# A change to a kernel

A Trainium2 kernel in raw Bass. Each change is traced through the code before it is run; then its result is given, and at the end why.

## The inputs

From the reference program:

~~~python
D_MODEL = 1024
BATCH = 1
SEQ = 512
DEPTH = 2
GRID_W = 64
CTX_LEN = 256
EPS = 1e-6
ADA_CHUNKS = 6
MLA_HEADS = 4
MLA_NOPE = 64
MLA_ROPE = 32
MLA_QK = MLA_NOPE + MLA_ROPE
MLA_V = 64
MLA_Q_LORA = 192
MLA_KV_LORA = 128
ROPE_THETA = 10000.0
Q_BLOCK = 128
GDN_HEADS = 4
GDN_DK = 128
GDN_DV = 128
GDN_CONV = 3
GDN_CHUNK = 64
POOL_WINDOWS = (2, 4, 8, 16)
POOL_GROUP = 64
POOL_WIDTH = POOL_GROUP * len(POOL_WINDOWS)
D_MIX = MLA_HEADS * MLA_V + GDN_HEADS * GDN_DV + POOL_WIDTH
N_EXPERTS = 16
EC_CAPACITY_FACTOR = 2
D_EXPERT = 512
IN_SPLITS = (MLA_Q_LORA, MLA_KV_LORA, MLA_ROPE,
             GDN_HEADS * GDN_DK, GDN_HEADS * GDN_DK, GDN_HEADS * GDN_DV, GDN_HEADS * GDN_DV,
             2 * GDN_HEADS, 2 * GDN_HEADS, POOL_WIDTH)
IN_COLS = sum(IN_SPLITS)
kernel_name = "hybrid_mla_gdn_pool_ecmoe_dit"
~~~

The reference program's inputs, by name, type and shape:

~~~text
x: float32 [1, 512, 1024]
c: float32 [1, 1024]
ctx: float32 [1, 256, 1024]
c_ctx: float32 [1024]
ada_w: float32 [2, 1024, 6144]
ada_b: float32 [2, 6144]
norm1_g: float32 [2, 1024]
norm2_g: float32 [2, 1024]
w_in: float32 [2, 1024, 2672]
mla_q_a_norm: float32 [2, 192]
mla_w_uq: float32 [2, 192, 384]
mla_kv_a_norm: float32 [2, 128]
mla_w_ukv: float32 [2, 128, 512]
mla_q_norm: float32 [2, 96]
mla_k_norm: float32 [2, 96]
gdn_conv_w: float32 [2, 3, 1536]
gdn_a_log: float32 [2, 2, 4]
gdn_dt_bias: float32 [2, 2, 4]
gdn_norm_g: float32 [2, 128]
pool_w: float32 [2, 4, 64, 64]
pool_scale: float32 [2, 256]
w_out: float32 [2, 1024, 1024]
moe_router: float32 [2, 1024, 16]
moe_w_gate: float32 [2, 16, 1024, 512]
moe_w_up: float32 [2, 16, 1024, 512]
moe_w_down: float32 [2, 16, 512, 1024]
~~~

## The kernel

This version passes the check below. Parts that the changes do not touch are left out, as marked.

~~~python
from contextlib import ExitStack
import numpy as np
import concourse.bass as bass
from concourse import mybir
F32 = mybir.dt.float32
ALU = mybir.AluOpType
ACT = mybir.ActivationFunctionType
AX = mybir.AxisListType
P = 128
D = 1024
KD = D // P
CTX = 256
# ... lines 13 to 24 left out
GH = 4
# ... lines 26 to 36 left out
LEVELS = 7
HALF = P // 2
# ... lines 39 to 58 left out
SLOT_COLS = 256
# ... lines 60 to 64 left out
IN_LOADS = [("pool", OFF[9], OFF[10]), ("qlkv", 0, SLOT_COLS), ("kvr", SLOT_COLS, OFF[3])]
IN_LOADS += [("qkv%d" % j, OFF[3] + 256 * j, OFF[3] + 256 * (j + 1)) for j in range(6)]
IN_LOADS += [("z%d" % j, OFF[6] + 256 * j, OFF[6] + 256 * (j + 1)) for j in range(2)]
def shape_constants():
    s = np.arange(P)
    out = {"k_ident": np.eye(P, dtype=np.float32)}
    out["k_tri"] = np.stack([s[:, None] <= s[None, :], s[:, None] >= s[None, :]], 1).astype(np.float32)
    lev = np.zeros((P, 2, LEVELS, HALF), np.float32)
    half = HALF * (s // HALF)[:, None] + np.arange(HALF)[None, :]
    for n in range(LEVELS - 1):
        b = 1 << n
        same = (s[:, None] // (2 * b)) == (half // (2 * b))
        low_row, low_col = (s[:, None] // b) % 2 == 0, (half // b) % 2 == 0
        lev[:, 0, n] = same & ~low_row & low_col
        lev[:, 1, n] = same & low_row & ~low_col
    lev[:, :, LEVELS - 1] = (s[:, None] == half)[:, None, :]
    out["k_lev"] = lev
# ... lines 82 to 103 left out
def build_program(nc, A, out):
    ctx = ExitStack()
    with ctx:
# ... lines 107 to 112 left out
        ring = sb("ring", [P, SLOTS, KD * SLOT_COLS])
        big = sb("big", [P, 12 * T])
        sz = sb("sz", [P, 4 * T])
        dT = sb("dT", [P, 2, T])
# ... lines 117 to 120 left out
        lev = sb("lev", [P, 2, LEVELS, HALF])
        wbuf = sb("wbuf", [P, 2 * GH * HALF])
# ... lines 123 to 140 left out
        psum = ctx.enter_context(nc.psum_tensor("psum", [P, BANKS, 512], F32))
# ... lines 142 to 144 left out
        def at(t, first, shape):
            n = int(np.prod(shape))
            v = t[:, first:first + n]
            if len(shape) == 2:
                return v.rearrange("p (a b) -> p a b", a=shape[0])
            if len(shape) == 3:
                return v.rearrange("p (a b c) -> p a b c", a=shape[0], b=shape[1])
            if len(shape) == 4:
                return v.rearrange("p (a b c d) -> p a b c d", a=shape[0], b=shape[1], c=shape[2])
            return v
# ... lines 155 to 169 left out
        rtrow = dT[0:N_EXP, :, :].rearrange("p c t -> p (c t)")[:, 2 * SLOT_COLS:2 * SLOT_COLS + T]
# ... lines 171 to 189 left out
        gEB = [at(arena, (10 + d) * G1, (GH, P)) for d in range(2)]
        gV = [at(arena, (12 + d) * G1, (GH, P)) for d in range(2)]
        gK = [at(arena, (14 + d) * G1, (GH, P)) for d in range(2)]
        gKD = [at(arena, (16 + d) * G1, (GH, P)) for d in range(2)]
        lent = ring[:, LENT:SLOTS, :].rearrange("p s c -> p (s c)")
        gX = at(lent, 0, (2, GH, P))
# ... lines 196 to 201 stand in the diff
        gZ = at(wbuf, 0, (GH, HALF))
        eye = lev[:, 0, LEVELS - 1, :]
        szT = at(sz, 0, (4, T))
        arow = dT[:, :, :].rearrange("p c t -> p (c t)")[:, 0:2 * SLOT_COLS].rearrange("p (a c) -> p a c", a=2)
        hrow = at(big, 0, (NT, D))
        n_slot = KD * SLOT_COLS
# ... lines 208 to 210 left out
        places = [at(big, NT * D, (KD, SLOT_COLS)), xT[:, :, 0:CTX], at(sz, 0, (2, D)), at(arena, 7 * T, (2, D)),
                  at(big, CT * D, (2, D)), at(big, CT * D + n_slot, (2, D))]
        assert CTX == SLOT_COLS and NT * D + n_slot <= 12 * T
# ... lines 214 to 217 left out
        tkw = dT[0:CTX_ROW + N_EXP, :, :].rearrange("p c t -> p (c t)")[:, 2 * SLOT_COLS:2 * SLOT_COLS + SEQ]
# ... lines 219 to 291 left out
        def product_ready(eng, key, i=None):
            b, n, per = where[key]
            eng.wait_ge(bank_full[b], plus(n + 1, per, i))
            return psum[:, b, :]
        def read_out(ins, key):
            ins.then_inc(bank_free[where[key][0]], 1)
        def evacuated(eng, key, i=None):
            b, n, per = where[key]
            eng.wait_ge(bank_free[b], plus(n + 1, per, i))
# ... lines 301 to 342 left out
        def _(pe):
            held = []
            def claim(key):
                while turn[0] % BANKS in held:
                    turn[0] += 1
                b = turn[0] % BANKS
                turn[0] += 1
                if uses[b]:
                    pe.wait_ge(bank_free[b], uses[b])
                where[key] = (b, uses[b], 0)
                uses[b] += 1
                return psum[:, b, :]
            def done(ins, key):
                ins.then_inc(bank_full[where[key][0]], 1)
# ... lines 357 to 369 left out
            def stay_warm(n):
# ... lines 371 to 376 left out
                for _ in range(n):
                    pe.matmul(psum[:, b, :], lhsT=lev[:, 0, 0:2, :], rhs=lev[:, 0:2, 0:4, :], start=True, stop=True)
            def sum_over_partitions(l, which, sqs, sqd):
# ... lines 380 to 382 left out
                lat = claim(("ss", l, which, 1))
                need = which == 1 or l == 0
                con = claim(("ss", l, which, 0)) if need else None
                pe.wait_ge(s[sqd], KD)
                done(pe.matmul(lat, lhsT=ones[:, :], rhs=sqsum[:, CTX:T], start=True, stop=True), ("ss", l, which, 1))
                if need:
                    done(pe.matmul(con[:, 0:CTX], lhsT=ones[:, :], rhs=sqsum[:, 0:CTX], start=True, stop=True),
# ... lines 390 to 392 left out
            def ada_columns(a, o):
                evacuated(pe, ("ar", a))
                for j in range(SLOT_COLS // P):
# ... lines 396 to 399 left out
            def ada_load(half):
                a = ada[0]
                key = ("ar", a)
                if half == 0:
                    ada[1] = claim(key)
                    held.append(where[key][0])
                    ada[2] = weights(("ada", a, None))
                for k in range(half * KD // 2, (half + 1) * KD // 2):
                    r = 32 * (k % 4)
                    m = pe.matmul(ada[1][r:r + 32, 0:SLOT_COLS], lhsT=scol[:, 2 * k:2 * k + 32], rhs=ada[2][:, k, :],
                                  start=half == 0, stop=half == 1)
                if half == 1:
                    if not ada_starts(a):
                        m = ada_columns(a - 1, ada[1][:, SLOT_COLS:])
                    done(m, key)
# ... lines 415 to 417 left out
            def ada_last(a):
                key = ("am", a)
                b = claim(key)
                done(ada_columns(a, b), key)
            pe.wait_ge(s_ident, 16 * 3)
            b = claim("c")
            done(pe.transpose(b[:, 0:16], cstage, ident[0:16, 0:16]), "c")
# ... lines 425 to 427 left out
            for k in range(KD):
                for half, tiles in enumerate((range(0, 4), range(4, 6))):
                    key = ("x", k, half)
                    b = claim(key)
                    for j, i in enumerate(tiles):
                        m = pe.transpose(b[:, j * P:(j + 1) * P], xin[:, i, k * P:(k + 1) * P], ident[:, :])
                    done(m, key)
            for l in range(DEPTH):
# ... lines 436 to 440 left out
                b = claim(("cols", l))
                done(pe.transpose(b[:, 0:N_COLS], pstage[0:N_COLS, :], ident[0:N_COLS, 0:N_COLS]), ("cols", l))
# ... lines 443 to 466 left out
                def token_rows(key, src, ts, r=0):
                    n = src.shape[0]
                    b = claim(key)
                    for i in ts:
                        m = pe.transpose(b[:, i * n:(i + 1) * n], src[:, i * P:(i + 1) * P], ident[r:r + n, r:r + n])
                    done(m, key)
# ... lines 473 to 496 left out
                b = claim(("rs", l))
# ... lines 498 to 509 left out
                done(m, ("rs", l))
# ... lines 511 to 513 left out
                def project(n):
# ... lines 515 to 517 left out
                    b = claim(key)
# ... lines 519 to 523 left out
                    done(m, key)
                def turn_rows(n):
                    kind, i = jobs[n]
                    key = (kind + "t", l, i)
                    b = claim(key)
# ... lines 529 to 531 left out
                    done(m, key)
# ... lines 533 to 543 left out
                for m in range(8, 12):
                    qkv(m, qkv_segs(m))
                    if m >= 8:
                        for c in (2 * m - 16, 2 * m - 15):
                            pe.wait_ge(s["lsq"], c + 1)
                            for g in qkv_segs(c):
                                t0, n = SEGS[g]
                                key = ("ln", l, c, g)
                                b = claim(key)
                                done(pe.matmul(b[:, 0:n], lhsT=ones[:, :], rhs=l2b[:, c % 2, t0:t0 + n], start=True,
                                               stop=True), key)
                def gate_steps():
                    for m in range(4):
# ... lines 557 to 559 left out
                        bs = [(g, key, claim(key)) for g, key in bs]
                        held.extend(where[key][0] for _, key, _ in bs)
                        for k in range(KD):
                            for g, key, b in bs:
# ... lines 564 to 566 left out
                                if k == KD - 1:
                                    done(x, key)
# ... lines 569 to 575 left out
                def scores(i, h):
                    k0 = 0
                    for part, nk in enumerate(keys_of(i)):
                        key = ("s", l, i, h, part)
                        b = claim(key)
                        done(pe.matmul(b[:, 0:nk * P], lhsT=QT[0:QK, h, i * P:(i + 1) * P],
# ... lines 582 to 590 left out
                def weighted(n):
                    i, h = calls[n]
                    nk = sum(keys_of(i))
                    if h == 0:
                        claim(("o", l, i))
# ... lines 596 to 604 left out
                    else:
                        done(m, ("o", l, i))
                        held.remove(where[("o", l, i)][0])
                def turn_attention(n):
                    i, h = calls[n]
                    if h == H - 1:
                        key = ("at", l, i)
                        b = claim(key)
# ... lines 613 to 615 left out
                        done(m, key)
                scores(*calls[0])
                for n, (i, h) in enumerate(calls):
# ... lines 619 to 624 left out
                    for part, nk in enumerate(keys_of(i)):
                        key = ("pt", l, i, h, part)
                        b = claim(key)
# ... lines 628 to 630 left out
                        done(m, key)
# ... lines 632 to 638 left out
                for c in range(2):
                    for g in segs:
                        key = ("pm", l, c, g)
                        b = claim(key)
                        pe.wait_ge(s["pool"], c + 1)
                        t0, n = SEGS[g]
                        done(pe.matmul(b[:, 0:n], lhsT=poolw[:, c, :], rhs=dT[:, c, t0:t0 + n], start=True,
# ... lines 646 to 648 left out
                b = claim(("gc", l))
# ... lines 650 to 656 left out
                done(m, ("gc", l))
                pe.wait_ge(s["lmul"], 2 * GH)
                j_out = 0 if need_ctx else CT
                def heads(key, f, wait=None):
                    b = claim(key)
                    for h in range(GH):
                        m = f(b[:, h * P:(h + 1) * P], h)
                    done(m, key)
                def gdn_piece(what, j, d):
# ... lines 666 to 668 left out
                    if what == "g" and j == 0:
                        heads(("g", l, j, d), lambda o, h: pe.matmul(
                            o, lhsT=gb[:, 0, i, d * GH + h:d * GH + h + 1].to_broadcast([P, P]), rhs=tri[:, d, :],
# ... lines 672 to 683 left out
                    elif what == "wt":
# ... lines 685 to 687 left out
                        heads(("wt", l, j, d), lambda o, h: pe.matmul(
                            o, lhsT=gK[d][:, h, :], rhs=gX[:, d, h, :], start=True, stop=True))
                    elif what == "v":
# ... lines 691 to 694 left out
                        b = claim(("v", l, j, d))
                        for h in range(GH):
                            o = b[:, h * P:(h + 1) * P]
                            m = pe.matmul(o, lhsT=gX[:, d, h, :], rhs=gV[d][:, h, :], start=True, stop=j == 0)
                            if j:
                                m = pe.matmul(o, lhsT=gK[d][:, h, :], rhs=S[:, d, h, :], start=False, stop=True)
                        done(m, ("v", l, j, d))
                    elif what == "go" and use_o:
                        b = claim(("go", l, j, d))
# ... lines 704 to 712 left out
                        done(m, ("go", l, j, d))
                    elif what == "st" and j < NT - 1:
                        evacuated(pe, ("v", l, j, d))
                        heads(("st", l, j, d), lambda o, h: pe.matmul(
                            o, lhsT=gKD[d][:, h, :], rhs=gV[d][:, h, :], start=True, stop=True))
                def gdn_between(j, slot):
                    for what, i, d in between(j, slot):
                        gdn_piece(what, i, d)
                    if l == 0:
# ... lines 722 to 727 stand in the diff
                evacuated(pe, ("gc", l))
                b = claim(("gt", l))
                done(pe.transpose(b[0:2 * NT * GH, 0:P], gc.rearrange("p d i h -> p (d i h)"), ident[:, :]), ("gt", l))
                for j in range(NT):
                    x = gXC[j % 2]
                    pe.wait_ge(s["ml"], (LEVELS - 1) * j + 1)
                    for d in range(2):
# ... lines 735 to 742 stand in the diff
                    for n in range(1, LEVELS - 1):
                        pe.wait_ge(s["ml"], (LEVELS - 1) * j + n + 1)
# ... lines 745 to 785 stand in the diff
                            m = pe.matmul(b[r, h * HALF:(h + 1) * HALF], lhsT=x[r, d, 0, h, :], rhs=gZ[r, h, :],
                                          start=True, stop=True)
                    done(m, key)
                    gdn_between(j, 2 * LEVELS - 2)
                for what in ("wt", "v", "go"):
                    for d in range(2):
                        gdn_piece(what, NT - 1, d)
                def head_squares(h):
                    pe.wait_ge(s["osq"], h + 1)
                    for g in segs:
                        t0, n = SEGS[g]
                        key = ("on", l, h, g)
                        b = claim(key)
                        done(pe.matmul(b[:, 0:n], lhsT=ones[:, :], rhs=sqb[:, h % 2, t0:t0 + n], start=True,
                                       stop=True), key)
                out_w, out_b = {}, {}
                def out_part(n, ks):
                    if n // 2 not in out_w:
                        out_w[n // 2] = weights(("out", l, n // 2))
                    if n not in out_b:
                        out_b[n] = [(g, claim(("y", l, n, g))) for g in segs]
                        held.extend(where[("y", l, n, g)][0] for g in segs)
                    w, c = out_w[n // 2], n % 2 * P
                    for k in ks:
                        if k in OUT_GDN:
                            pe.wait_ge(s["mixd"], k - OUT_GDN[0] + 1)
                        for g, b in out_b[n]:
# ... lines 813 to 815 left out
                            if k == OUT_GDN[-1]:
                                done(m, ("y", l, n, g))
# ... lines 818 to 834 left out
                bs = [(g, claim(("rtT", l, g))) for g in segs]
                for k in range(KD):
                    pe.wait_ge(s["h2"], k + 1)
                    for g, b in bs:
# ... lines 839 to 841 left out
                        if k == KD - 1:
                            done(m, ("rtT", l, g))
# ... lines 844 to 846 left out
                def token_major(ts):
                    for i in ts:
                        for q in range(2):
                            key = ("hr", l, i, q)
                            b = claim(key)
# ... lines 852 to 854 left out
                            done(m, key)
                token_major((CT, CT + 1))
                pe.wait_ge(s["aff"], 1)
                for g in segs:
                    key = ("aT", l, g)
                    b = claim(key)
# ... lines 861 to 863 left out
                    done(m, key)
# ... lines 865 to 872 left out
                for g in reversed(segs):
                    key = ("tk", l, g)
                    b = claim(key)
# ... lines 876 to 878 left out
                    done(m, key)
# ... lines 880 to 1024 left out
                turn_tokens(lambda name: claim(("first", l, name)), lambda m, name: done(m, ("first", l, name)),
# ... lines 1026 to 1094 left out
        def _(sp):
# ... lines 1096 to 1112 left out
            def part_of_pair(n, l, first, part):
# ... lines 1114 to 1120 left out
                if part < SLOTS:
                    sp.dma_start(slot(n, KD // 2, 2 * SLOT_COLS), src).then_inc(slot_full[slot_of[n]], 16)
# ... lines 1123 to 1222 left out
        def _(act):
# ... lines 1224 to 1244 left out
            def ada_mods(a, b):
                return act.copy(modraw[:, 2 * a:2 * a + 2, :].rearrange("p m c -> p (m c)"), b[:, 0:4])
            def ada_out(a):
                key = ("ar", a)
                b = product_ready(act, key)
                m = act.copy(arow[:, a % 2, :], b[:, 0:SLOT_COLS])
                if not ada_starts(a):
                    m = ada_mods(a - 1, b[:, SLOT_COLS:])
# ... lines 1253 to 1270 left out
            def narrow(l, name, dst, gs):
                for g in gs:
# ... lines 1273 to 1275 left out
                    read_out(act.copy(dst[:, t0:t0 + n], b[0:dst.shape[0], 0:n]), key)
# ... lines 1277 to 1285 left out
            for k in range(KD):
                b = product_ready(act, ("x", k, 1))
                read_out(act.copy(xT[:, k, 512:T], b[:, 0:256]), ("x", k, 1))
# ... lines 1289 to 1294 left out
            for dst, name in ((tri[:, :, :], "k_tri"), (rope[:, :, :, :], "k_rope"),
                              (poolc[:, :, :], "k_pool"), (lev[:, :, :, :], "k_lev")):
                act.dma_start(dst, A[name]).then_inc(s_const, 16)
            for l in range(DEPTH):
# ... lines 1299 to 1312 left out
                for c in range(2):
                    for g in segs:
# ... lines 1315 to 1317 left out
                        read_out(act.copy(U[:, c, UO[g]:UO[g] + n], b[:, 0:n]), key)
# ... lines 1319 to 1328 left out
                for g in (0, 1):
                    t0, n = SEGS[g]
                    b = product_ready(act, ("in", l, "kvr", g))
                    act.copy(kabrow[:, t0:t0 + n], b[64:64 + KAB, 0:n])
# ... lines 1333 to 1341 left out
                def turned(n):
# ... lines 1343 to 1346 left out
                    read_out(act.copy(dst, b[0:QK, :].rearrange("p (h c) -> p h c", h=H)), key)
# ... lines 1348 to 1401 left out
                def turned_att(i):
                    b = product_ready(act, ("at", l, i))
                    read_out(act.copy(QT[:, 0:2, i * P:(i + 1) * P],
                                      b[:, 0:2 * P].rearrange("p (c t) -> p c t", c=2)), ("at", l, i))
                def gate_out(m):
                    for g in segs:
# ... lines 1408 to 1410 left out
                        read_out(act.copy(szT[:, m, t0:t0 + w], b[:, 0:w]), key)
# ... lines 1412 to 1414 left out
                for n, (i, h) in enumerate(calls):
# ... lines 1416 to 1436 left out
                    if len(parts) == 2:
# ... lines 1438 to 1441 left out
                        read_out(act.copy(PTs[l][n % 2][:, 4:6, :].rearrange("p j c -> p (j c)"), b[:, 0:2 * P]), key)
# ... lines 1443 to 1446 left out
                act.copy(mixT[:, 0:2, t_first:T], QT[:, 0:2, t_first:T]).then_inc(s["att"], 1)
# ... lines 1448 to 1492 left out
                read_out(act.copy(grow, b[0:2 * NT * GH, 0:P]), ("gt", l))
                evacuated(act, ("gt", l))
                act.dma_start(gD[l].rearrange("d i h c -> (d i h) c"), grow).then_inc(s["grow"], 16)
                act.wait_ge(s["grow"], 16)
                for d in range(2):
                    decay_rows(1, d)
                for j in range(NT):
                    gdn_between(j, 0)
# ... lines 1501 to 1509 stand in the diff
                    read_out(act.mul(gZ.rearrange("p h c -> p (h c)"), b[:, 0:GH * HALF], -1.0), key)
                    gdn_between(j, 2 * LEVELS - 3)
                    gdn_between(j, 2 * LEVELS - 2)
                for d in range(2):
                    gdn_piece("wt", NT - 1, d)
                for d in range(2):
# ... lines 1516 to 1537 left out
                for g in reversed(segs):
                    t0, n = SEGS[g][0] // P, SEGS[g][1] // P
                    here = range(t0, t0 + n)
                    for i in [i for i in here if i in (CT, CT + 1)] + [i for i in reversed(here) if i not in (CT, CT + 1)]:
                        for q in range(2):
                            b = product_ready(act, ("hr", l, i, q))
                            read_out(act.copy(hrow[:, i, q * 512:(q + 1) * 512], b), ("hr", l, i, q))
# ... lines 1545 to 1555 left out
                def tokens(name_of, i, q):
                    key = name_of("x%d" % q)
                    b = product_ready(act, key, i)[:, 0:4 * CAP].rearrange("p (k c) -> p k c", k=2)
                    copy_slots(act.copy, b, xs, q, need_ctx, lambda m: read_out(m, key))
                by_dma = need_ctx
                def pair(here, i, nxt):
                    def copy_out(name, dst):
                        b = product_ready(act, here(name), i)
                        read_out(act.copy(dst, b[:, 0:dst.shape[1]]), here(name))
# ... lines 1565 to 1592 left out
            for i in range(CT, NT):
                b = product_ready(act, ("out", i, 0))
                read_out(act.copy(orow[:, i - CT, 0:512], b), ("out", i, 0))
        @block.vector
        def _(dve):
            chain = [0, 0]
            def link(ins, l):
                chain[l] += 1
                ins.then_inc(sems[l]["dve"], 1)
                dve.wait_ge(sems[l]["dve"], chain[l])
# ... lines 1603 to 1619 left out
            def modulation(l, part):
                m0, m1 = ((0, 2 * KD), (2 * KD, 6 * KD))[part]
                x = mods_of[l][:, m0:m1, :]
                link(dve.tensor_tensor(x, x, cols[:, m0:m1].unsqueeze(2).to_broadcast([P, m1 - m0, 2]), ALU.add), l)
                m0, c0 = ((KD, COL_N1), (4 * KD, COL_N2))[part]
                dve.scalar_tensor_tensor(
                    out=amod_of[l][:, part, :, :], in0=mods_of[l][:, m0:m0 + KD, :], scalar=1.0,
                    in1=cols[:, c0:c0 + KD].unsqueeze(2).to_broadcast([P, KD, 2]), op0=ALU.add,
# ... lines 1628 to 1630 left out
            def ada_out(a):
                key = ("ar", a)
                b = product_ready(dve, key)
                dve.tensor_copy(arow[:, a % 2, :], b[:, 0:SLOT_COLS])
                read_out(ada_mods(a - 1, b[:, SLOT_COLS:]), key)
# ... lines 1636 to 1640 left out
            for l in range(DEPTH):
# ... lines 1642 to 1692 left out
                link(dve.reciprocal(rs12[:, :, 1:2], rs12[:, :, 1:2]), l)
                link(dve.reciprocal(rs12[:, i0:NT, 0:1], rs12[:, i0:NT, 0:1]), l)
                b = product_ready(dve, ("kab", l))[:, 0:NT * KAB].rearrange("p (i c) -> p i c", i=NT)
                dve.wait_ge(s["par"], 16 * PAR_DMAS)
                link(dve.tensor_tensor(abw[:, 0, :, :], b[:, :, ROPE:ROPE + 8], gpar[:, 1, :].unsqueeze(1).to_broadcast(
# ... lines 1698 to 1706 left out
                def scale_rows(n):
# ... lines 1708 to 1717 left out
                    else:
# ... lines 1719 to 1721 left out
                        link(dve.tensor_copy(r[:, :, NOPE:QK], krp[:, i, :].unsqueeze(1).to_broadcast([P, H, ROPE])),
# ... lines 1723 to 1726 left out
                    link(dve.tensor_tensor(rtmp, r, r, ALU.mult), l)
                    dve.tensor_reduce(ss4[:, n % 2, :], rtmp, AX.X, ALU.add).then_inc(s["row1"], 1)
                def norm_rows(n):
                    dve.wait_ge(s["rowr"], n + 1)
                    link(dve.reciprocal(ss4[:, n % 2, :], ss4[:, n % 2, :]), l)
                    r = rows[:, n % 2, :, :]
                    dve.tensor_tensor(r, r, ss4[:, n % 2, :].unsqueeze(2).to_broadcast([P, H, QK]), ALU.mult
                                      ).then_inc(s["rowa"], 1)
                def outer_taps(m, gs=None):
                    for g in gs or qkv_segs(m):
# ... lines 1737 to 1741 left out
                        link(dve.scalar_tensor_tensor(out=a, in0=b[:, 0:n - 1], scalar=cols[:, COL_CONV + m:
# ... lines 1743 to 1757 left out
                def gate_decays():
                    dve.wait_ge(s["abln"], 1)
                    link(dve.scalar_tensor_tensor(out=abe[:, :, :], in0=abw[:, 0, :, :], scalar=0.0, in1=abe[:, :, :],
                                                  op0=ALU.max, op1=ALU.add), l)
                    dve.scalar_tensor_tensor(out=gb[:, 0, :, :], in0=abe[:, :, :], scalar=-1.0,
                                             in1=ealog.unsqueeze(1).to_broadcast([P, NT, 8]), op0=ALU.mult,
                                             op1=ALU.mult)
                    link(dve.tensor_scalar(abw[:, 1, :, :], abw[:, 1, :, :], 1.0, None, ALU.add), l)
# ... lines 1766 to 1774 left out
                def row_max(n):
# ... lines 1776 to 1781 left out
                    for part, nk in enumerate(parts):
                        b = product_ready(dve, ("s", l, i, h, part))
                        link(dve.reduce_max(mx[:, n % 2, part:part + 1], b[:, 0:nk * P], AX.X), l)
# ... lines 1785 to 1787 left out
                def attention_out(n):
# ... lines 1789 to 1791 left out
                    if i >= CT:
                        link(dve.tensor_tensor(rden, sm[:, i % 2, :, 0], sm[:, i % 2, :, 1], ALU.add), l)
                    else:
                        link(dve.tensor_copy(rden, sm[:, i % 2, :, 0]), l)
                    link(dve.reciprocal(rden, rden), l)
                    b = product_ready(dve, ("o", l, i))
                    for c in range(2):
                        m = dve.tensor_tensor(
                            att_of(i)[:, c, :].rearrange("p (h c) -> p h c", h=2),
                            b[:, c * P:(c + 1) * P].rearrange("p (h c) -> p h c", h=2),
                            rden[:, 2 * c:2 * c + 2].unsqueeze(2).to_broadcast([P, 2, DV]), ALU.mult)
# ... lines 1803 to 1828 left out
                for d in range(2):
                    link(dve.tensor_tensor(bg[:, d, :, :], bg[:, d, :, :], gb[:, 1, :, d * GH:(d + 1) * GH],
# ... lines 1831 to 1833 left out
                rows_of = [slice(r * HALF, (r + 1) * HALF) for r in range(2)]
                def gdn_piece(what, j, d):
# ... lines 1836 to 1838 left out
                    if what == "g":
# ... lines 1840 to 1845 left out
                        dve.tensor_tensor(gE[j % 2][d], b, g1.unsqueeze(2).to_broadcast([P, GH, P]), ALU.subtract)
# ... lines 1847 to 1850 left out
                        dve.tensor_copy(gt4[:, j % 2, d, 1, :], b[:, :, end]).then_inc(s["xg"], 1)
                    elif what == "kk":
                        b = product_ready(dve, key).rearrange("p (h c) -> p h c", h=GH)
                        dve.wait_ge(s["eb"], 2 * j + d + 1)
                        if j:
                            dve.wait_ge(s["ml"], (LEVELS - 1) * j)
# ... lines 1857 to 1864 stand in the diff
                        x = gE[j % 2][d].rearrange("p h c -> p (h c)")
                        read_out(dve.tensor_tensor(x, b, x, ALU.mult), key)
                    elif what == "kv":
                        key = ("kr", l, j, d)
                        b = product_ready(dve, key).rearrange("p (h c) -> p h c", h=GH)
                        dve.wait_ge(s["dex"], 2 * j + d + 1)
                        dve.tensor_tensor(gK[d], b, bg[:, d, i, :].unsqueeze(2).to_broadcast([P, GH, P]), ALU.mult)
                        read_out(dve.tensor_tensor(gKD[d], b, gt4[:, j % 2, d, 0, :].unsqueeze(2).to_broadcast(
# ... lines 1873 to 1876 left out
                        read_out(dve.tensor_tensor(gV[d], b, be.unsqueeze(2).to_broadcast([P, GH, P]), ALU.mult), key)
# ... lines 1878 to 1902 left out
                eyes = eye.unsqueeze(1).to_broadcast([P, GH, HALF])
# ... lines 1904 to 1906 left out
                for j in range(NT):
                    for d in range(2):
                        key = ("t0", l, j, d)
                        b = product_ready(dve, key)[:, 0:GH * HALF].rearrange("p (h c) -> p h c", h=GH)
                        read_out(dve.tensor_tensor(gXC[j % 2][:, d, 1, :, :], eyes, b, ALU.subtract), key)
                    gdn_between(j, 0)
                    for n in range(1, LEVELS - 1):
                        for d in range(2):
                            key = ("z", l, j, d, n)
                            b = product_ready(dve, key)[:, 0:GH * HALF].rearrange("p (h c) -> p h c", h=GH)
                            read_out(dve.tensor_tensor(gW[:, d, :, :], eyes, b, ALU.subtract), key)
                        gdn_between(j, 2 * n - 1)
                        gdn_between(j, 2 * n)
                    gdn_between(j, 2 * LEVELS - 3)
                    key = ("u6", l, j)
                    b = product_ready(dve, key)[:, 0:GH * HALF].rearrange("p (h c) -> p h c", h=GH)
                    for d in range(2):
                        r, c = rows_of[d], rows_of[1 - d]
                        m = dve.tensor_copy(gX[r, d, :, c], b[r, :, :])
                    read_out(m, key)
                    gdn_between(j, 2 * LEVELS - 2)
# ... lines 1928 to 1933 left out
                for h in range(GH):
# ... lines 1935 to 1937 left out
                    link(dve.tensor_tensor(o, o, r, ALU.mult), l)
# ... lines 1939 to 1955 left out
                link(dve.tensor_reduce(rt6[:, i0:NT], b, AX.X, ALU.max), l)
                a = aff[:, i0:NT, :]
                r = rt6[:, i0:NT].unsqueeze(2).to_broadcast([P, nt, N_EXP])
                link(dve.tensor_tensor(a, b, r, ALU.subtract), l)
# ... lines 1960 to 1963 left out
                link(dve.tensor_reduce(rt6[:, i0:NT], a, AX.X, ALU.add), l)
                link(dve.reciprocal(rt6[:, i0:NT], rt6[:, i0:NT]), l)
# ... lines 1966 to 1975 left out
                for r8 in range(CAP_L // 8):
                    best = top_gate[0:np_, 8 * r8:8 * r8 + 8]
                    link(dve.max(best, w), l)
                    link(dve.max_index(top_token[0:np_, 8 * r8:8 * r8 + 8], best, w), l)
                    if r8 < CAP_L // 8 - 1:
                        link(dve.match_replace(w, best, w, -1.0), l)
                for g in reversed(segs):
                    r, cap = (slice(0, N_EXP), CAP_L) if g else (slice(CTX_ROW, CTX_ROW + N_EXP), CAP_C)
                    for x, src in enumerate((top_token, top_gate)):
                        m = dve.tensor_copy(top_rows[r, x, :].rearrange("p (a c) -> p a c", c=cap),
                                            src[r, 0:cap].unsqueeze(1).to_broadcast([N_EXP, P // cap, cap]))
# ... lines 1987 to 2009 left out
                def pair(here, i, nxt):
# ... lines 2011 to 2014 left out
                    dve.tensor_copy(gnow.unsqueeze(1), now).then_inc(s["cur"], 1)
# ... lines 2016 to 2068 left out
        def _(pool):
            chain = [0, 0]
            def link(ins, l):
                chain[l] += 1
                ins.then_inc(sems[l]["pool_e"], 1)
                pool.wait_ge(sems[l]["pool_e"], chain[l])
# ... lines 2075 to 2099 left out
            for l in range(DEPTH):
# ... lines 2101 to 2116 left out
                for c in range(2):
# ... lines 2118 to 2120 left out
                    link(pool.tensor_tensor(BA[:, 1:UW], u[:, 1:UW], u[:, 0:UW - 1], ALU.add), l)
                    link(pool.tensor_tensor(BB[:, 2:UW - 1], BA[:, 1:UW - 2], BA[:, 3:UW], ALU.add), l)
                    if c == 1:
                        link(pool.tensor_tensor(BA[:, 4:UW - 3], BB[:, 2:UW - 5], BB[:, 6:UW - 1], ALU.add), l)
                        link(pool.tensor_tensor(BB[:, 8:UW - 7], BA[:, 4:UW - 11], BA[:, 12:UW - 3], ALU.add), l)
                    for half, src in ((0, BA), (1, BB)):
                        r = slice(64 * half, 64 * half + 64)
                        for g in segs:
                            t0, n = SEGS[g]
                            link(pool.tensor_scalar(dT[r, c, t0:t0 + n], src[r, UO[g]:UO[g] + n], poolc[r, c, 16:17],
                                                    None, ALU.mult), l)
                    for g in segs:
                        t0, n = SEGS[g]
                        x = dT[:, c, t0:t0 + 8]
                        link(pool.tensor_tensor(x, x, poolc[:, c, 0:8], ALU.mult), l)
                        x = dT[:, c, t0 + n - 8:t0 + n]
                        link(pool.tensor_tensor(x, x, poolc[:, c, 8:16], ALU.mult), l)
                        x = dT[:, c, t0:t0 + n]
# ... lines 2139 to 2141 left out
                        else:
                            link(m, l)
                if l == 0:
                    pool.wait_ge(s["zrow"], 1)
                    pool.dma_start(accD.rearrange("(i p) d -> p i d", p=P),
                                   zeros.unsqueeze(1).to_broadcast([P, SEQ // P, D])).then_inc(s["scat"], 16)
                pool.wait_ge(s["par"], 16 * PAR_DMAS)
                jobs, units = row_jobs(l)
                for n, (kind, i) in enumerate(jobs):
                    pool.wait_ge(s["rowa"], n + 1)
                    r = rows[:, n % 2, :, :]
                    w = rown[:, 0 if kind == "k" else 1, :].unsqueeze(1).to_broadcast([P, H, QK])
                    m = pool.tensor_tensor(r, r, w, ALU.mult)
                    if i >= CT:
                        link(m, l)
                        x = r[:, :, NOPE:QK]
                        link(pool.tensor_tensor(rot1, x, rope[:, i - CT, 0, :].unsqueeze(1).to_broadcast(
# ... lines 2159 to 2161 left out
                        for a in range(2):
                            link(pool.tensor_tensor(rot2[:, :, :, a, :], x4[:, :, :, 1 - a, :],
                                                    s4[:, :, a, :].unsqueeze(1).to_broadcast([P, H, 2, ROPE // 4]),
# ... lines 2165 to 2170 left out
                rows_of = [slice(r * HALF, (r + 1) * HALF) for r in range(2)]
                j_out = 0 if need_ctx else CT
                for d in range(2):
                    link(pool.memset(gX[rows_of[1 - d], d, :, rows_of[d]], 0.0), l)
                def decays(j):
                    for d in range(2):
# ... lines 2177 to 2179 left out
                        i = tile_of(d, j)
                        pool.tensor_tensor(gEB[d], gE[j % 2][d], gb[:, 1, i, d * GH:(d + 1) * GH].unsqueeze(2)
                                           .to_broadcast([P, GH, P]), ALU.mult).then_inc(s["eb"], 1)
                    for d in range(2):
                        if need_ctx or tile_of(d, j) >= CT:
                            pool.wait_ge(s["eb"], 2 * j + d + 1)
# ... lines 2186 to 2192 stand in the diff
                        evacuated(pool, ("kk", l, j, d))
                    if j:
                        product_ready(pool, ("z", l, j - 1, 1, 4))
                    masked(0)
                    pool.wait_ge(s["ml"], (LEVELS - 1) * j + 1)
                    if j >= 2:
                        product_ready(pool, ("u6", l, j - 2))
                    pool.tensor_tensor(gXC[j % 2][:, :, 0, :, :], eye.unsqueeze(1).unsqueeze(1).to_broadcast(
                        [P, 2, GH, HALF]), gML[0], ALU.subtract).then_inc(s["x0"], 1)
# ... lines 2202 to 2213 left out
                for j in range(NT):
                    for d in range(2):
                        product_ready(pool, ("t0", l, j, d))
                    pool.wait_ge(s["x0"], j + 1)
                    masked(2)
                    for n in range(3, LEVELS - 1):
                        product_ready(pool, ("z", l, j, 1, n - 2))
                        masked(n)
# ... lines 2222 to 2228 stand in the diff
                    if j + 1 < NT:
# ... lines 2230 to 2237 stand in the diff
                        begin(j + 1)
                        queries(j + 1)
                product_ready(pool, ("rt", l))
                pool.memset(tkw, -2.0).then_inc(s["tok"], 1)
                for j in range(SEQ // CAP_L):
                    m = pool.tensor_scalar(tokrow[:, j * CAP_L:(j + 1) * CAP_L], iota[:, 0:CAP_L], float(j * CAP_L),
# ... lines 2244 to 2280 left out
def copy_slots(copy, b, xs, q, need_ctx, finish):
    lat = b[:, :, 0:2 * CAP_L].rearrange("p k (e c) -> p k e c", e=2)
    m = copy(xs[:, 2 * q:2 * q + 2, :, 0:CAP_L], lat)
    if need_ctx:
        con = b[:, :, 2 * CAP_L:2 * CAP].rearrange("p k (e c) -> p k e c", e=2)
        m = copy(xs[:, 2 * q:2 * q + 2, :, CAP_L:CAP], con)
# ... lines 2287 to 2303 left out
~~~

## The check

Each version is built for the chip and then run in the instruction-level simulator with its race detector on. The run must end, and the outputs must be finite and agree with the reference within bounds. A version can fail by a data race, a semaphore race, a deadlock, NaN or inf, wrong values, a read of memory that it has not written, or a refusal by the build. The simulator fills memory that was never written with NaN and refuses most reads of bytes that still belong to an earlier tile.

## Change 1, to the kernel above

~~~diff
--- before.py
+++ after.py
@@ -196,6 +196,7 @@
         gXC = [at(lent, 2 * G1 + 2 * q * G1, (2, 2, GH * HALF)).rearrange("p d x (h c) -> p d x h c", h=GH)
                for q in range(2)]
         gAC = at(lent, 6 * G1, (2, GH, HALF))
+        gAS = at(dT[:, :, :].rearrange("p c t -> p (c t)"), 2 * SLOT_COLS, (2, GH, HALF))
         gAO = [at(lent, 7 * G1 + q * GH * HALF, (GH, HALF)) for q in range(2)]
         gML = [at(mlaw, q * G1, (2, GH, HALF)) for q in range(2)]
         gW = at(wbuf, 0, (2, GH, HALF))
@@ -722,6 +723,7 @@
                         if slot < 2 * ADA_CHUNK:
                             ada_load(slot % 2)
                 rows_of = [slice(r * HALF, (r + 1) * HALF) for r in range(2)]
+                across = [(rows_of[r], rows_of[1 - r]) for r in range(2)]
                 for what in ("g", "kk", "qk"):
                     for d in range(2):
                         gdn_piece(what, 0, d)
@@ -735,8 +737,8 @@
                         key = ("t0", l, j, d)
                         b = claim(key)
                         for h in range(GH):
-                            for r in rows_of:
-                                m = pe.matmul(b[r, h * HALF:(h + 1) * HALF], lhsT=gML[0][r, d, h, :], rhs=eye[r, :],
+                            for r, o in across:
+                                m = pe.matmul(b[o, h * HALF:(h + 1) * HALF], lhsT=gML[0][r, d, h, :], rhs=eye[r, :],
                                               start=True, stop=True)
                         done(m, key)
                     gdn_between(j, 0)
@@ -745,41 +747,47 @@
                         for d in range(2):
                             key = ("z", l, j, d, n)
                             b = claim(key)
-                            evacuated(pe, ("x", l, j, d, n - 1) if n > 1 else ("t0", l, j, d))
+                            evacuated(pe, ("xb", l, j, d, n - 1) if n > 1 else ("t0", l, j, d))
                             for h in range(GH):
-                                for r in rows_of:
-                                    m = pe.matmul(b[r, h * HALF:(h + 1) * HALF], lhsT=gML[n % 2][r, d, h, :],
-                                                  rhs=x[r, d, 1, h, :], start=True, stop=True)
+                                for r, o in across:
+                                    m = pe.matmul(b[r, h * HALF:(h + 1) * HALF], lhsT=gML[n % 2][o, d, h, :],
+                                                  rhs=x[o, d, 1, h, :], start=True, stop=True)
                             done(m, key)
                         gdn_between(j, 2 * n - 1)
                         if n == 1:
                             pe.wait_ge(s["x0"], j + 1)
                         for d in range(2):
-                            key = ("x", l, j, d, n)
+                            key, other = ("x", l, j, d, n), ("xb", l, j, d, n)
                             b = claim(key)
+                            b2 = claim(other)
+                            if n > 1:
+                                evacuated(pe, ("x", l, j, d, n - 1))
                             evacuated(pe, ("z", l, j, d, n))
                             for h in range(GH):
                                 for r in rows_of:
-                                    pe.matmul(b[r, h * HALF:(h + 1) * HALF], lhsT=gW[r, d, h, :],
-                                              rhs=x[r, d, 0, h, :], start=True, stop=True)
-                                for r in rows_of:
-                                    m = pe.matmul(b[r, (GH + h) * HALF:(GH + h + 1) * HALF], lhsT=x[r, d, 0, h, :],
-                                                  rhs=gW[r, d, h, :], start=True, stop=True)
+                                    m = pe.matmul(b[r, h * HALF:(h + 1) * HALF], lhsT=gW[r, d, h, :],
+                                                  rhs=x[r, d, 0, h, :], start=True, stop=True)
+                                for r, o in across:
+                                    m2 = pe.matmul(b2[o, h * HALF:(h + 1) * HALF], lhsT=x[r, d, 0, h, :],
+                                                   rhs=gW[r, d, h, :], start=True, stop=True)
                             done(m, key)
+                            done(m2, other)
                         gdn_between(j, 2 * n)
                     key = ("z6", l, j)
                     b = claim(key)
                     for d in range(2):
-                        evacuated(pe, ("x", l, j, d, LEVELS - 2))
+                        evacuated(pe, ("xb", l, j, d, LEVELS - 2))
                     for h in range(GH):
                         for d in range(2):
-                            m = pe.matmul(b[rows_of[d], h * HALF:(h + 1) * HALF], lhsT=gAO[j % 2][rows_of[1 - d], h, :],
-                                          rhs=x[rows_of[1 - d], d, 1, h, :], start=True, stop=True)
+                            m = pe.matmul(b[rows_of[d], h * HALF:(h + 1) * HALF], lhsT=gAO[j % 2][rows_of[d], h, :],
+                                          rhs=x[rows_of[d], d, 1, h, :], start=True, stop=True)
                     done(m, key)
                     gdn_between(j, 2 * LEVELS - 3)
                     key = ("u6", l, j)
                     b = claim(key)
                     evacuated(pe, ("z6", l, j))
+                    for d in range(2):
+                        evacuated(pe, ("x", l, j, d, LEVELS - 2))
                     for h in range(GH):
                         for d in range(2):
                             r = rows_of[d]
@@ -1501,9 +1509,10 @@
                     for n in range(1, LEVELS - 1):
                         gdn_between(j, 2 * n - 1)
                         for d in range(2):
-                            key = ("x", l, j, d, n)
-                            b = product_ready(act, key)
-                            read_out(act.copy(gXC[j % 2][:, d, :, :, :].rearrange("p x h c -> p (x h c)"), b), key)
+                            for w, name in ((1, "xb"), (0, "x")):
+                                key = (name, l, j, d, n)
+                                b = product_ready(act, key)[:, 0:GH * HALF]
+                                read_out(act.copy(gXC[j % 2][:, d, w, :, :].rearrange("p h c -> p (h c)"), b), key)
                         gdn_between(j, 2 * n)
                     key = ("z6", l, j)
                     b = product_ready(act, key)
@@ -1857,8 +1866,9 @@
                         for r in range(2):
                             c = slice(r * HALF, (r + 1) * HALF)
                             dve.tensor_tensor(gAC[c, d, :, :], b[c, :, c], gEB[d][c, :, c], ALU.mult)
+                            dve.tensor_tensor(gAS[rows_of[1 - r], d, :, :], b[c, :, c], gEB[d][c, :, c], ALU.mult)
                         c, r = rows_of[d], rows_of[1 - d]
-                        read_out(dve.tensor_tensor(gAO[j % 2][r, :, :], b[r, :, c], gEB[d][r, :, c], ALU.mult), key)
+                        read_out(dve.tensor_tensor(gAO[j % 2][c, :, :], b[r, :, c], gEB[d][r, :, c], ALU.mult), key)
                     elif what == "qk" and use_o:
                         b = product_ready(dve, key)
                         dve.wait_ge(s["dm"], 2 * (j - j_out) + d + 1)
@@ -2186,7 +2196,7 @@
                             pool.tensor_tensor(gE[j % 2][d], gE[j % 2][d], tri[:, d, :].unsqueeze(1).to_broadcast(
                                 [P, GH, P]), ALU.mult).then_inc(s["dm"], 1)
                 def masked(n):
-                    pool.tensor_tensor(gML[n % 2], gAC, lev[:, :, n, :].unsqueeze(2).to_broadcast([P, 2, GH, HALF]),
+                    pool.tensor_tensor(gML[n % 2], gAS if n else gAC, lev[:, :, n, :].unsqueeze(2).to_broadcast([P, 2, GH, HALF]),
                                        ALU.mult).then_inc(s["ml"], 1)
                 def begin(j):
                     for d in range(2):
@@ -2222,7 +2232,7 @@
                     if j + 1 < NT:
                         decays(j + 1)
                     for d in range(2):
-                        evacuated(pool, ("x", l, j, d, LEVELS - 2))
+                        evacuated(pool, ("xb", l, j, d, LEVELS - 2))
                         if j:
                             product_ready(pool, ("v", l, j - 1, d))
                     pool.wait_ge(s["ml"], (LEVELS - 1) * (j + 1))
@@ -2230,8 +2240,8 @@
                         pool.wait_ge(s["eb"], 2 * j + 4)
                         if j + 1 >= j_out:
                             pool.wait_ge(s["dm"], 2 * (j + 1 - j_out) + 2)
-                    link(pool.tensor_copy(gX[rows_of[0], :, :, rows_of[0]], gXC[j % 2][rows_of[0], :, 1, :, :]), l)
-                    pool.tensor_copy(gX[rows_of[1], :, :, rows_of[1]], gXC[j % 2][rows_of[1], :, 1, :, :]
+                    link(pool.tensor_copy(gX[rows_of[0], :, :, rows_of[0]], gXC[j % 2][rows_of[1], :, 1, :, :]), l)
+                    pool.tensor_copy(gX[rows_of[1], :, :, rows_of[1]], gXC[j % 2][rows_of[0], :, 1, :, :]
                                      ).then_inc(s["xd"], 1)
                     pool.wait_ge(s["xd"], j + 1)
                     if j + 1 < NT:
~~~

### Trace

1. Hunks in order.
- Aliases: `gAS`, 512 columns of `dT` from column 512.
- PE setup: `across` = [(low, high), (high, low)].
- PE `t0`: output moves to the opposite 64 rows.
- PE `z`: reads rows `o` of `gML` and `x[..,1]`, writes rows `r`; waits on `("xb",..)`.
- PE `x`: split into banks `b` (key `x`) and `b2` (key `xb`), with a new wait on the old `x`.
- PE `z6`/`u6`: `gAO` and `x[..,1]` read at `rows_of[d]`; `u6` gains an `x` wait.
- ACT: two 256-column copies, `xb` first.
- DVE `kk`: extra `gAS` writes; `gAO` lands in rows `c`.
- Pool: `masked(n)` reads `gAS` for n > 0; the end wait becomes `xb`; the `gX` copies cross halves.

2. Bounds of `gAS`. T is 256 + 512 = 768, so `dT` flattens to 1536 columns. The shape (2, 4, 64) is 512 elements, columns 512 to 1023. `arow` holds 0 to 511, so the ada rows written during the layer-0 loop do not touch it. No new SBUF is allocated.

3. Does `gAS` meet the other users of that part of `dT`? Pooling writes `dT`, and the `pm` matmuls read it after `pe.wait_ge(s["pool"], c + 1)`. The first DVE write to `gAS` waits for `kk` of j = 0, which PE issues after every `pm`. The Trainium skill on TensorE states that matmuls start and complete in program order, so `kk` full implies the `pm` reads are over.
At the other end, `pool.memset(tkw, -2.0)` covers columns 512 to 1023, after `product_ready(pool, ("rt", l))`, and the last `gAS` readers are Pool's own masks. Those masks feed the z matmuls through `ml`, so they finished long before `rt`. `rtrow` follows the router products too. Whether another omitted line uses `dT` inside the scan cannot be seen; no printed line does.

4. Is every `gAS` byte written before `masked` reads it? For each d, r = 0 writes rows 64–127 and r = 1 writes rows 0–63, all heads and 64 columns. The `kk` bank release sits on the following `gAO` instruction, and `begin` waits `evacuated(pool, ("kk", l, j, d))` for both d before `masked(0)`. VectorE is strict FIFO, and that release is on the last of the five writes. No DVE instruction there reads what its neighbour wrote.
Reuse: DVE at j waits `ml` ≥ 6j. With `masked` 0 to 5 per tile, 6j (30 at j = 5) includes the last mask of tile j-1. `masked(1)` is in omitted lines, but the constant `(LEVELS - 1) * j` counts six.

5. Operand legality. The new DVE instruction takes `b` from PSUM and `gEB` from SBUF, both starting at partition 64r, and writes at 64(1-r). One PSUM input is allowed, and there are not two SBUF inputs. The Trainium skill's Vector page tracks input and output start quadrants separately. The Pool copies read 64 rows and write the other 64; the data were written by ACT or DVE, so the warning on consecutive Pool instructions across cores does not bite. The skill does not expressly forbid or permit such an offset for a Pool copy. This remains a small doubt.

6. Values, using "block r" for the diagonal block of half r. `gAC` rows r hold block r; `gAS` rows o hold block r. For n = 1..5 the `lev` masks use `(s // b) % 2` with b = 2..32, and the `same` test with 2b up to 64; shifting s by 64 also shifts `half` by 64, so both halves carry the same pattern. Multiplying swapped data by `lev` is correct.
`t0` writes block r into rows o, so `x[..,1]` starts swapped; `eyes` is an identity in each half. `x0` uses `gML[0]` from `gAC`, unswapped.
`z` multiplies `gML[o]` (block r) with `x[o, d, 1]` (block r) and writes rows r. `gW` is unswapped. `x` goes r to r; `xb` goes r to o. The layout repeats for n = 1 to 5.

7. Last level. For d = 0, `gAO[rows 0]` now holds rows 64–127, columns 0–63 of the product, and `x[rows 0, 0, 1]` holds block 1. The old code used the same two operands at rows 64–127. Output rows 0–63 are the same. For d = 1 the halves exchange. `u6` reads unswapped `x[r, d, 0]` and `gZ[r]`. The `gX` copies fetch block 0 from rows 64–127 and block 1 from rows 0–63, and so undo the swap.

8. Row tiles sharing a bank. In `b`, row tile 0 writes rows 0–63 and tile 64 writes 64–127; in `b2`, tile 0 writes 64–127 and tile 64 writes 0–63. No bank × quadrant receives both row tiles. `t0` and `z` are wholly crossed; `z6` and `u6` are straight. Each bank's first 256 columns are filled on all 128 rows, as the ACT copies and DVE subtractions need.

9. Can ACT overwrite `x[..,0]` while `xb` matmuls still read it? `done(m, key)` sits on the h = 3, r = 1 matmul, with two `m2` matmuls after it. ACT takes `(1, "xb")` first, and `done(m2, other)` is on the very last matmul. By the time ACT reaches `x`, both reads are complete. Closed by that order.
The `x[..,1]` write is safe: z of the same n preceded it on PE. `z(n+1)` waits `xb(n)`, and the x matmuls wait `x(n)` when n + 1 > 1. At n = 1, `t0` and `x0` cover the two halves.
`gW`: DVE rewrites it after z(n+1), issued after all x/xb matmuls of n.

10. The dropped Pool wait on `x`. Pool's `gX` copies read only `x[..,1]`, covered by `xb` at n = 5. Pool next writes `gXC[j % 2][..,0]` at j + 2 after `product_ready(pool, ("u6", l, j))`; `u6` on PE waited `evacuated(("x", .., 5))`, so ACT's last write precedes it. DVE's rewrite of `x[..,1]` at j + 2 needs `t0`, which needs `ml` ≥ 6(j+2)+1, after Pool's copies.

11. Do two more banks per level and tile close a cycle? Claims per level rise from 2 z + 2 x to 2 z + 4 x, plus gate pieces; layer 0 may hold one bank for ada. ACT frees x and xb without later PE work, and DVE frees z likewise. `kk(j+1)` on DVE needs `eb(j+1)` and `ml` ≥ 6(j+1); the latter needs z at n = 3. An earlier slot would block DVE before that z in the old program too. Other pieces' slots are in omitted lines; no printed wait points forward from a bank claimed just before. Bank counters grow one per use, so `evacuated` values stay unambiguous.

12. Names: `xb` is claimed on PE before PE waits on it, and the ACT and Pool keys match `(name, l, j, d, n)`. `rows_of` exists in the DVE and Pool scopes before use.

13. Weighing: no step reached a failure. The riskiest new access is ACT's rewrite of `x[..,0]`, closed by copying `xb` first; next is `gAS` in `dT`, closed by PE order before and the `rt` wait after. Residual doubts are the Pool half-crossing copy, omitted `dT` users and omitted piece slots. The forecast is a pass.

Verdict before the run: it passes the check (chance of passing: 82 in 100).

### Result

The version passed the check. It also gave the right result on a Trainium2 chip.

## Why change 1 passed

A near version failed with a data race:

~~~text
PsumBankConflict: PSUM bank conflict (core 0): PE WRITE(psum) and the earlier PE WRITE(psum) both use PSUM bank 5, partitions 64-95, and nothing orders them: the earlier instruction is PE instruction #933 and engine PE is only synchronized with PE instructions through #919. PSUM collision: two Tensor Engine matmuls from different row tiles (stationary operands at SBUF partitions 64 and 0, tiling mode 64x64) write the same PSUM bank quadrant (partitions 64-127 and 64-127) without ordering. The PE array runs different row tiles of one tiling mode concurrently; on trn2 this is NRT error 1004 (PSUM_COLLISION) at 4 or more fp32 columns per matmul and silently wrong sums at 1-2 columns.
[cut]
~~~

From that version to this one (the hunks that bear on the fault; 3 others are left out):

~~~diff
--- before.py
+++ after.py
@@ -758,20 +758,24 @@
                             pe.wait_ge(s["x0"], j + 1)
                         for d in range(2):
-                            key = ("x", l, j, d, n)
+                            key, other = ("x", l, j, d, n), ("xb", l, j, d, n)
                             b = claim(key)
+                            b2 = claim(other)
+                            if n > 1:
+                                evacuated(pe, ("x", l, j, d, n - 1))
                             evacuated(pe, ("z", l, j, d, n))
                             for h in range(GH):
                                 for r in rows_of:
-                                    pe.matmul(b[r, h * HALF:(h + 1) * HALF], lhsT=gW[r, d, h, :],
-                                              rhs=x[r, d, 0, h, :], start=True, stop=True)
+                                    m = pe.matmul(b[r, h * HALF:(h + 1) * HALF], lhsT=gW[r, d, h, :],
+                                                  rhs=x[r, d, 0, h, :], start=True, stop=True)
                                 for r, o in across:
-                                    m = pe.matmul(b[o, (GH + h) * HALF:(GH + h + 1) * HALF], lhsT=x[r, d, 0, h, :],
-                                                  rhs=gW[r, d, h, :], start=True, stop=True)
+                                    m2 = pe.matmul(b2[o, h * HALF:(h + 1) * HALF], lhsT=x[r, d, 0, h, :],
+                                                   rhs=gW[r, d, h, :], start=True, stop=True)
                             done(m, key)
+                            done(m2, other)
                         gdn_between(j, 2 * n)
                     key = ("z6", l, j)
                     b = claim(key)
                     for d in range(2):
-                        evacuated(pe, ("x", l, j, d, LEVELS - 2))
+                        evacuated(pe, ("xb", l, j, d, LEVELS - 2))
                     for h in range(GH):
                         for d in range(2):
@@ -1504,7 +1510,8 @@
                         gdn_between(j, 2 * n - 1)
                         for d in range(2):
-                            key = ("x", l, j, d, n)
-                            b = product_ready(act, key)
-                            read_out(act.copy(gXC[j % 2][:, d, :, :, :].rearrange("p x h c -> p (x h c)"), b), key)
+                            for w, name in ((1, "xb"), (0, "x")):
+                                key = (name, l, j, d, n)
+                                b = product_ready(act, key)[:, 0:GH * HALF]
+                                read_out(act.copy(gXC[j % 2][:, d, w, :, :].rearrange("p h c -> p (h c)"), b), key)
                         gdn_between(j, 2 * n)
                     key = ("z6", l, j)
~~~

The place most likely to break is the pair of products at each level. The straight ones write rows `r` from operands at rows `r`; the crossed ones write rows `o` from operands at rows `r`. Put in one PSUM bank, the two meet in every quadrant from different row tiles, at different columns. What keeps it right is `b2 = claim(other)`: straight products go to `b`, crossed ones to `b2[o, ...]`, so within either bank each quadrant gets one row tile only.

The near version wrote the crossed products to `b[o, (GH + h) * HALF:...]`, the same bank. Its message names two PE writes in bank 5, stationary operands at partitions 64 and 0, both on partitions 64-127, unordered. In the printed loop the stationary operand at 64 that writes 64-127 is `gW[r, ...]` with r the upper half, and the one at 0 that writes 64-127 is `x[r, d, 0, h, :]` with r the lower half.

The deciding rule is in the message and on the skill's PSUM page: different row tiles of one tiling mode may not write one quadrant of a bank at the same time, and disjoint columns do not help. The split also needs its waits: ACT copies `xb` before `x`, and `m2` is the last matmul, so both reads of `x[r, d, 0, h, :]` end before that half is overwritten.

The trace in hindsight. Step 8 decided it: separate banks leave no bank and quadrant with two row tiles. Step 9 closes the other real risk, the early overwrite.

Step 4's five writes are two `gAC`, two `gAS` and one `gAO`. Its "DVE at j waits `ml` ≥ 6j" is enough with six masks per tile; five are printed, and `masked(1)` is in omitted lines, as the step says.

Steps 3, 4, 11 and 13 rest partly on left-out lines. The pass settles, in the simulator, the omitted `dT` users, the bank claims and the Pool half-crossing copies; the chip run gave the right result too.

To carry over. When a change makes matmuls write rows other than those of their operands, list for each PSUM bank which row tile writes each quadrant, disjoint columns included, and check that two row tiles of one tiling mode never share one without ordering.
